# A change to a kernel

A Trainium2 kernel in Tile. Each change is traced through the code before it is run; then its result is given, and at the end why.

## The inputs

From the reference program:

~~~python
D_MODEL = 1024
BATCH = 1
SEQ = 512
DEPTH = 2
DEC_BATCH = 8
DEC_SEQ = 8
PAST_LEN = 4096
PAGE_SIZE = 128
N_MIXERS = 4
ALPHA = (2 * DEPTH) ** 0.25
BETA = (8 * DEPTH) ** -0.25
LN_EPS = 1e-5
RMS_EPS = 1e-5
S5_WIDTH = D_MODEL
S5_GROUP = 16
S5_GROUPS = S5_WIDTH // S5_GROUP
S5_STATE = 64
POOL_WIDTH = D_MODEL
POOL_WINDOWS = (2, 4, 8, 16)
POOL_GROUP = POOL_WIDTH // len(POOL_WINDOWS)
POOL_BUF = max(POOL_WINDOWS) - 1
CMLP_WIDTH = D_MODEL
CMLP_CHUNK = 128
CMLP_HEADS = 4
CMLP_HEAD_DIM = CMLP_WIDTH // CMLP_HEADS
SSD_INNER = 2 * D_MODEL
SSD_HEAD_DIM = 64
SSD_HEADS = SSD_INNER // SSD_HEAD_DIM
SSD_STATE = 128
SSD_GROUPS = 4
SSD_CONV = 4
SSD_CHUNK = 128
SSD_CONV_DIM = SSD_INNER + 2 * SSD_GROUPS * SSD_STATE
SSD_PROJ = SSD_INNER + SSD_CONV_DIM + SSD_HEADS
PEER_HEADS = 8
PEER_NKEYS = 128
PEER_EXPERTS = PEER_NKEYS * PEER_NKEYS
PEER_TOPK = 16
PEER_QDIM = 256
PEER_HALF = PEER_QDIM // 2
PEER_BLOCK = 128
kernel_name = 'hybrid_s5_pool_gmlp_ssd_peer_step'
~~~

The reference program's inputs, by name, type and shape:

~~~text
x_prompt: float32 [1, 512, 1024]
x_sample: float32 [8, 8, 1024]
state_s5_re: float32 [8, 64, 64]
state_s5_im: float32 [8, 64, 64]
state_pool: float32 [8, 15, 1024]
state_ssd_conv: float32 [8, 3, 3072]
state_ssd: float32 [8, 32, 64, 128]
s5_w_in: float32 [1024, 1024]
s5_a_re: float32 [64, 64]
s5_a_im: float32 [64, 64]
s5_log_dt: float32 [64]
s5_b_re: float32 [64, 64, 16]
s5_b_im: float32 [64, 64, 16]
s5_c_re: float32 [64, 16, 64]
s5_c_im: float32 [64, 16, 64]
s5_d: float32 [1024]
s5_w_glu: float32 [1024, 1024]
s5_b_glu: float32 [1024]
s5_w_out: float32 [1024, 1024]
pool_w_in: float32 [1024, 1024]
pool_w_grp: float32 [4, 256, 256]
pool_scale: float32 [1024]
pool_w_out: float32 [1024, 1024]
cmlp_w_in: float32 [1024, 2048]
cmlp_b_in: float32 [2048]
cmlp_ln_g: float32 [1024]
cmlp_ln_b: float32 [1024]
cmlp_w_s: float32 [4, 128, 128]
cmlp_b_s: float32 [4, 128]
cmlp_w_out: float32 [1024, 1024]
ssd_w_in: float32 [1024, 5152]
ssd_conv_w: float32 [4, 3072]
ssd_conv_b: float32 [3072]
ssd_dt_bias: float32 [32]
ssd_a_log: float32 [32]
ssd_d: float32 [32]
ssd_norm_g: float32 [2048]
ssd_w_out: float32 [2048, 1024]
ln1_g: float32 [2, 1024]
ln1_b: float32 [2, 1024]
ln2_g: float32 [2, 1024]
ln2_b: float32 [2, 1024]
peer_w_q: float32 [2, 1024, 2048]
peer_keys: float32 [2, 8, 2, 128, 128]
peer_u: float32 [2, 16384, 1024]
peer_v: float32 [2, 16384, 1024]
~~~

## The kernel

This version passes the check below. Parts that the changes do not touch are left out, as marked.

~~~python
from contextlib import ExitStack
import numpy as np
import concourse.bass as bass
import concourse.tile as tile
from concourse import mybir
F32 = mybir.dt.float32
F32R = mybir.dt.float32r
F16 = mybir.dt.float16
I32 = mybir.dt.int32
U32 = mybir.dt.uint32
AF = mybir.ActivationFunctionType
OP = mybir.AluOpType
X = mybir.AxisListType.X
PSUM = bass.MemoryType.PSUM
DRAM = bass.MemoryType.DRAM
D = 1024
KD = 8
SEQ = 512
NB = 8
TS = 64
NT = SEQ + TS
NC = 72
ND = 384
NX = 640
ALPHA = float(4.0 ** 0.25)
EPS = 1e-5
MAGIC = 12582912.0
GS = 16384.0
STEP = -1.0
NG = 12
CR0, CR, GC, PRE = -10.0, (4.5, 6.8), (2.0, 2.0), 1
NPO = 36
XB, WS, WG = 5, (3, 2), 3
PA, HB = 6, 3
SW = 0.55
BT, GB, HC = 1, 32, 2.0
GE, S3, S4 = 0.98, 90, 4
VL = (43, 44, 45)
ORDER = [a for a in range(128) if (a + 1) * NPO // 128 > a * NPO // 128]
ORDER += [a for a in range(128) if a not in ORDER]
OFF = [0, 16, 24, 29, 33, 36, 38, 40] + list(range(42, 50))
class Weights:
    def __init__(self, k, pool, srcs):
        self.k, self.pool, self.srcs = k, pool, srcs
        self.raw, self.hl = {}, {}
        self.nl = self.nh = self.ns = self.nu = 0
    def load(self, n):
        while self.nl < min(n, len(self.srcs)):
            src, nk = self.srcs[self.nl][:2]
            t = self.pool.tile([128, KD, 128], F32, name="wr", bufs=3)
            self.k.nc.sync.dma_start(t[:, :nk], src)
            self.raw[self.nl] = t[:, :nk]
            self.nl += 1
    def high(self, n):
        while self.nh < min(n, len(self.srcs)):
            self.load(self.nh + 1)
            nk = self.srcs[self.nh][1]
            h = self.pool.tile([128, KD, 128], F32R, name="wh", bufs=2)
            self.k.nc.scalar.activation(h[:, :nk], self.raw[self.nh], AF.Copy)
            self.hl[self.nh] = [h]
            self.nh += 1
    def split(self, n):
        self.high(n)
        while self.ns < min(n, len(self.srcs)):
            nk = self.srcs[self.ns][1]
            h, l = self.hl[self.ns][0], self.pool.tile([128, KD, 128], F32R, name="wl", bufs=2)
            e = self.k.nc.gpsimd if self.srcs[self.ns][2:] else self.k.nc.vector
            e.tensor_tensor(l[:, :nk], self.raw.pop(self.ns), h[:, :nk].bitcast(F32), op=OP.subtract)
            self.hl[self.ns].append(l)
            self.ns += 1
    def next(self, ahead=1):
        self.split(self.nu + 1)
        self.load(self.nu + 3)
        w = self.hl.pop(self.nu)
        self.nu += 1
        return w
    def next_raw(self):
        if self.nh > self.nu:
            return None
        self.load(self.nu + 3)
        w = self.raw.pop(self.nu)
        self.nu += 1
        self.nh = self.ns = self.nu
        return w
    def ahead(self, low=True):
        self.high(self.nu + 1)
        if low:
            self.split(self.nu + 1)
        self.load(self.nu + 3)
class Columns:
    def __init__(self, main):
        self.main, self.tail = main, None
    def __getitem__(self, i):
        p, k, cols = i
        a, b = cols.start or 0, cols.stop
        return self.main[p, k, a:b] if b <= ND else self.tail[p, k, a - ND:b - ND]
class K:
    def __init__(self, tc, I, O, dbg=None):
        self.tc, self.nc, self.I, self.O, self.dbg = tc, tc.nc, I, O, dbg or {}
        self.st, self.pre = {}, []
    def mm(self, out, lhsT, rhs, start, stop):
        self.nc.tensor.matmul(out, lhsT, rhs, start=start, stop=stop)
    def split(self, h, l, src):
        self.nc.scalar.activation(h, src, AF.Copy)
        self.nc.vector.tensor_tensor(l, src, h.bitcast(F32), op=OP.subtract)
    def pool(self, st, name, **kw):
        kw = dict(bufs=1, side="right", reuse_waits="tile") | kw
        return st.enter_context(self.tc.tile_pool(name=name, **kw))
    def ps(self):
        return self.psa.tile([128, 512], F32, name="pa")
    def psB(self):
        return self.psb.tile([128, 512], F32, name="pb")
    def run(self):
        with ExitStack() as ctx:
# ... lines 115 to 117 left out
            P = lambda name, bufs=1, **kw: ctx.enter_context(tc.tile_pool(name=name, bufs=bufs, **kw))
# ... lines 119 to 134 left out
    def consts(self):
        nc, c = self.nc, self.const
        V, G = nc.vector, nc.gpsimd
        it = c.tile([128, 128], I32, name="it")
        G.iota(it, pattern=[[1, 128]], base=0, channel_multiplier=-1)
        self.ident = c.tile([128, 128], F32, name="ident")
        V.tensor_scalar(self.ident, it, 0.0, None, op0=OP.is_equal)
        self.diag = c.tile([128, 16], F32, name="diag")
        V.tensor_scalar(it[:, :16], it[:, :16], 15, None, op0=OP.bitwise_and)
        V.tensor_scalar(self.diag, it[:, :16], 0.0, None, op0=OP.is_equal)
    def route_consts(self, c):
        nc = self.nc
        V, G = nc.vector, nc.gpsimd
        it2 = c.tile([128, 16], I32, name="it2")
        G.iota(it2, pattern=[[1, 16]], base=0, channel_multiplier=0)
        self.off = c.tile([128, 2, 16], F16, name="off")
        for r in range(16):
            G.memset(self.off[:, 0, r:r + 1], float(OFF[r]))
            G.memset(self.off[:, 1, r:r + 1], float(OFF[r] - (OFF[r - 1] if r else 0)))
        self.iota16 = c.tile([128, 16], F16, name="iota16")
        V.tensor_copy(self.iota16, it2)
    def passthrough(self):
        nc, I, O = self.nc, self.I, self.O
        Q = nc.sync
        z = self.zp.tile([128, 512], F32, name="zero")
# ... lines 160 to 172 left out
    def proj(self, outs, w, xh, xl, nk=KD, k0=0, ks=None):
        h, l = w
        for k in ks or range(nk):
            for i, (a, b) in enumerate(((h, xh), (h, xl), (l, xh))):
                for o, sl in outs:
                    self.mm(o, a[:, k, :], b[:, k0 + k, sl], k == 0 and i == 0, k == nk - 1 and i == 2)
    def exp_(self, out, x, p, tag):
        V = self.nc.vector
        n = x.shape[1]
        m, r, q = (p.tile([128, n], F32, name=f"{tag}{i}") for i in range(3))
        ti = p.tile([128, n], I32, name=f"{tag}i")
        yield V.tensor_scalar(r, x, 88.0, -87.0, op0=OP.min, op1=OP.max)
        yield V.tensor_scalar(m, r, 1.4426950408889634, MAGIC, op0=OP.mult, op1=OP.add)
        yield V.tensor_scalar(m, m, MAGIC, None, op0=OP.subtract)
        yield V.scalar_tensor_tensor(r, m, -0.693359375, r, op0=OP.mult, op1=OP.add)
        V.tensor_scalar(ti, m, 127.0, None, op0=OP.add)
        yield V.scalar_tensor_tensor(r, m, 2.12194440e-4, r, op0=OP.mult, op1=OP.add)
        V.tensor_scalar(ti, ti, 23, None, op0=OP.logical_shift_left)
# ... lines 191 to 193 left out
        yield V.scalar_tensor_tensor(out, q, 1.0, ti.bitcast(F32), op0=OP.add, op1=OP.mult)
    def sincos(self, sn, cs, ang, p):
        V = self.nc.vector
        n = ang.shape[1]
        m, r, z, s, c = (p.tile([128, n], F32, name=f"sc{i}") for i in range(5))
        yield V.tensor_scalar(m, ang, 0.15915494309189535, MAGIC, op0=OP.mult, op1=OP.add)
        yield V.tensor_scalar(m, m, MAGIC, None, op0=OP.subtract)
# ... lines 201 to 203 left out
        yield V.tensor_scalar(r, r, 0.5, None, op0=OP.mult)
        yield V.tensor_tensor(z, r, r, op=OP.mult)
# ... lines 206 to 213 left out
        V.scalar_tensor_tensor(s, s, 1.0, r, op0=OP.add, op1=OP.mult)
        yield V.scalar_tensor_tensor(c, c, -0.5, z, op0=OP.add, op1=OP.mult)
        V.scalar_tensor_tensor(cs, s, -2.0, s, op0=OP.mult, op1=OP.mult)
        yield V.tensor_scalar(c, c, 1.0, None, op0=OP.add)
        V.tensor_scalar(cs, cs, 1.0, None, op0=OP.add)
        yield V.scalar_tensor_tensor(sn, s, 2.0, c, op0=OP.mult, op1=OP.mult)
    def s5(self):
        tc, nc, I, O = self.tc, self.nc, self.I, self.O
        V, G, A, S = nc.vector, nc.gpsimd, nc.scalar, nc.sync
# ... lines 223 to 226 left out
        small = lambda n: p2.tile([128, 64], F32, name=n)
        ldt, lr, li = small("ldt"), small("lr"), small("li")
        A.dma_start(ldt, I["ldt"]); A.dma_start(lr, I["lam_r"]); A.dma_start(li, I["lam_i"])
        b1, b2, c1, c2 = (p2.tile([128, 64, 16], F32, name=k) for k in ("b1", "b2", "c1", "c2"))
        xH = p2.tile([128, KD, NT], F32R, name="x0H"); xL = p2.tile([128, KD, NT], F32R, name="x0L")
        xraw = {}
        def xload(k):
            xraw[k] = p2.tile([128, NT], F32, name="xraw", bufs=XB)
            S.dma_start(xraw[k], I["xT0"][:, k, :])
# ... lines 236 to 239 left out
        PW = p0.tile([128, 9, 2, 64], F32, name="PW")
        CL = p1.tile([128, 64, 9, 16], F32, name="CL")
        BT = LB.enter_context(tc.tile_pool(name="s5t", bufs=1, reuse_waits="tile")).tile([128, 64, 128], F32, name="BT")
        bb = p1.tile([128, 64, 16], F32, name="bb")
        U8 = p1.tile([128, 64, NC], F32, name="U8")
        tg = p2.tile([128, 4, 9, 16], F32, name="tg")
        bc = lambda a: a[:, :, None].to_broadcast([128, a.shape[1], 16])
        def cmul(E, outr, outi, ar, ai, b_r, b_i, t):
            E.tensor_tensor(outr, ar, b_r, op=OP.mult)
            E.tensor_tensor(t, ai, b_i, op=OP.mult)
            E.tensor_tensor(outr, outr, t, op=OP.subtract)
            E.tensor_tensor(outi, ar, b_i, op=OP.mult)
            E.tensor_tensor(t, ai, b_r, op=OP.mult)
            E.tensor_tensor(outi, outi, t, op=OP.add)
        def powered(E, jobs, a, b, last):
            def args(e, w):
                n, k = e.stop - e.start, len(range(9)[w])
                sh = [128, n, k, 16]
                pw = [PW[:, w, r, e].rearrange("p s e -> p e s")[:, :, :, None].to_broadcast(sh) for r in range(2)]
                return pw, [t[:, e, None, :].to_broadcast(sh) for t in (a, b)]
# ... lines 260 to 266 left out
        def params():
# ... lines 268 to 285 left out
            for _ in ex:
                pass
            V.memset(PW[:, 0, 0, :], 1.0)
            V.memset(PW[:, 0, 1, :], 0.0)
# ... lines 290 to 292 left out
            tmp = p2.tile([128, 4, 8, 16], F32, name="BL", bufs=4).rearrange("p a b c -> p a (b c)")[:, :, :64]
# ... lines 294 to 302 left out
            def taps(E, e0, t):
                e = slice(e0, e0 + 4)
                powered(E, [(CL[:, e], t, e, slice(0, 9))], c1, c2, OP.subtract)
# ... lines 306 to 319 left out
            for h in range(2):
                e = slice(32 * h, 32 * h + 32)
                BL = p2.tile([128, 4, 8, 16], F32, name="BL", bufs=4)
# ... lines 323 to 330 left out
            def turn(q, BL):
                for i in range(2):
                    o = self.psB()
                    for a in range(4):
                        nc.tensor.transpose(o[:, 128 * a:128 * a + 128], BL[i][:, a].rearrange("p s j -> p (s j)"), self.ident)
                    e = 8 * q + 4 * i
                    A.activation(BT[:, e:e + 4, :].rearrange("p a b -> p (a b)"), o, AF.Copy)
            last = None
            for q in range(8):
                BL, tb = ([p2.tile([128, 4, n, 16], F32, name=k, bufs=m)[:, :, :8] for _ in range(2)] for k, n, m in (("BL", 8, 4), ("tb", 9, 2)))
# ... lines 341 to 348 left out
            for e0 in range(4 * NG, 64, 4):
                taps(V, e0, p2.tile([128, 4, 9, 16], F32, name="tb", bufs=2))
# ... lines 351 to 364 left out
        du = self.dram.tile([D, NT], F32, name="du")
        duv = du.rearrange("(g j) (s c) -> s j g c", j=16, s=8)
        for m in range(KD):
# ... lines 368 to 371 left out
            uT = p2.tile([128, NT], F32, name="xraw", bufs=XB)
# ... lines 373 to 381 left out
        for _ in par:
            pass
        R2.close()
        p2 = self.pool(R2, "s5d")
        HS = p2.tile([128, 73, 2, 32], F32, name="HS")
        SS = p2.tile([128, 8, 2, 32], F32, name="SS")
        S.dma_start(HS[:, :8].rearrange("p a b c -> p (a b c)"), I["h0"])
        G.memset(HS[:, 8], 0.0)
        dk = p2.tile([128, 32], F32, name="dk"); dm = p2.tile([128, 32, 16], F32, name="dm")
# ... lines 391 to 393 left out
        Tb = [p3.tile([128, 16, 128], F32, name=f"T{q}") for q in range(3)]
        for q in range(3):
            G.memset(Tb[q], 0.0)
        def toeplitz(q):
            BR = p3.tile([128, 2, 8, 4, 16], F32, name="BR")
# ... lines 399 to 401 left out
            KT = p3.tile([128, 8, 128], F32, name="KT", bufs=2)
# ... lines 403 to 425 left out
        H2 = self.pool(R4, "s5h").tile([128, 73, 2, 32], F32, name="H2")
        AP = p2.tile([128, 8, 2, 2, 32], F32, name="AP")
        tap = p2.tile([128, 4, 32], F32, name="tap")
# ... lines 429 to 439 left out
        def swap(sl):
            for ri in range(2):
                for par in range(2):
                    d, s = H2[64 * ri:64 * ri + 64, sl, par], HS[64 * par:64 * par + 64, sl, ri]
                    if ri == par:
                        A.activation(d, s, AF.Copy)
                    else:
                        S.dma_start(d, s)
        def steps(jobs):
            ws = []
            for dst, h, si, a1, a2 in jobs:
                n = h.shape[1]
                hr = h[:, :, ::-1, :]
                w1, w2 = (p2.tile([128, 8, 2, 32], F32, name=k, bufs=2) for k in ("w1", "w2"))
# ... lines 454 to 463 left out
        H = HS[:, 9:].rearrange("p (b r) k g -> p b r k g", r=8)
# ... lines 465 to 474 left out
        dy = self.dram.tile([D, 8, NC], F32, name="dy")
        gp_ = L0.enter_context(tc.tile_pool(name="s5g", bufs=1, reuse_waits="tile"))
        gg = gp_.tile([128, KD, NT], F32, name="gg")
        bgl = gp_.tile([128, KD], F32, name="bgl")
        HF = gp_.tile([128, 9, 2, 32], F32, name="HF")
        S.dma_start(bgl, I["s5_b_glu"])
        yT = {}
        def yload(m, p, n=2):
            yT[m] = p.tile([128, NT], F32, name="yT", bufs=n)
            S.dma_start(yT[m], dy[128 * m:128 * m + 128].rearrange("d t c -> d (t c)"))
        def gelu(m):
            A.activation(gg[:, m, :], yT.pop(m), AF.Gelu_apprx_tanh)
# ... lines 487 to 508 left out
                        gp = g0 // 2 + a
                        self.mm(o[par][64 * h:64 * h + 64, NC * a:NC * a + NC],
                                CL[:, 32 * par + gp, 1 + 4 * h:5 + 4 * h, :].rearrange("p t i -> p (t i)"),
                                H2[:, :NC, par, gp], True, True)
            for par in range(2):
                ys = U8[:, g0 + par:g0 + 8:2, :]
                V.tensor_tensor(ys, ys, o[par][:, :4 * NC].rearrange("p (a c) -> p a c", a=4), op=OP.add)
            if g0 % 16 == 8:
                gs = slice(g0 - 8, g0 + 8)
                for m in range(max(0, g0 // 8 - 3), min(g0 // 8 - 1, 4)):
                    yload(m, gp_)
                    if m < 2:
                        gelu(m)
                for t in range(8):
                    (S if t % 2 else G).dma_start(dyv[t][:, gs, :], U8[16 * t:16 * t + 16, gs, :])
        for st in (R4, R3, R2, R1, R0):
            st.close()
        per = self.per = self.ctx.enter_context(tc.tile_pool(name="per", bufs=1, side="right", reuse_waits="tile"))
        self.x34 = per.tile([128, 2, D], F32, name="x34")
        self.xH, self.xL = (Columns(per.tile([128, KD, ND], F32R, name=n)) for n in ("xH", "xL"))
        self.x_tile()
        self.tails()
        oH, oL = self.xH, self.xL
        pw = self.pool(R0, "s5w")
        p5 = L1.enter_context(tc.tile_pool(name="s5f", bufs=1, reuse_waits="tile"))
        gH = p5.tile([128, KD, NT], F32R, name="gH"); gL = p5.tile([128, KD, NT], F32R, name="gL")
        for m in range(KD):
            if m in (0, 2):
                yload(m + 4, p5, 4)
                yload(m + 5, p5, 4)
            if m >= 2:
                gelu(m)
            self.split(gH[:, m], gL[:, m], gg[:, m, :])
            if m == 1:
                self.W.split(self.W.nu + 2)
        self.route_consts(per)
        def states():
            hf = HF.rearrange("p a r g -> p (a r) g")
            for a0, n in ((0, 2), (2, 4), (6, 4), (10, 4), (14, 4)):
                o = self.psB()
                for a in range(n):
                    nc.tensor.transpose(o[:32, 128 * a:128 * a + 128], hf[:, a0 + a, :], self.ident)
                hT = p5.tile([32, 4, 128], F32, name="hT", bufs=2)
                A.activation(hT[:, :n, :].rearrange("p a b -> p (a b)"), o[:32, :128 * n], AF.Copy)
                for a in range(n):
                    nm = "s5_re" if a % 2 == 0 else "s5_im"
                    dst = O[nm + "_p"][0] if a0 == 0 else O[nm + "_s"][(a0 + a - 2) // 2]
                    G.dma_start(dst.rearrange("(g r) p -> g (r p)", r=2), hT[:, a, :])
                yield
        def gate(m, o):
            s_ = p5.tile([128, 8, NC], F32, name="sg", bufs=2)
            for q in range(2):
                A.activation(s_[:, 4 * q:4 * q + 4, :].rearrange("p a b -> p (a b)"), o[q][:, :288], AF.Sigmoid, bias=bgl[:, m:m + 1])
            og = p5.tile([128, NC, 8], F32, name="og", bufs=2)
            V.tensor_tensor(og.rearrange("p c s -> p s c"), gg[:, m, :].rearrange("p (s c) -> p s c", s=8), s_, op=OP.mult)
            ogf = og.rearrange("p c s -> p (c s)")
            for c in (slice(0, ND), slice(ND, SEQ)):
                self.split(oH[:, m, c], oL[:, m, c], ogf[:, TS + c.start:TS + c.stop])
            self.split(oH[:, m, SEQ:NX].rearrange("p (r t) -> p r t", r=2), oL[:, m, SEQ:NX].rearrange("p (r t) -> p r t", r=2),
                       ogf[:, None, :TS].to_broadcast([128, 2, TS]))
        last = None
        for m in range(KD):
            outs = lambda o: [(o[q][:, :288], slice(288 * q, 288 * q + 288)) for q in range(2)]
            if m < 2:
                if m == 0:
                    first = [(self.W.next(), [self.ps(), self.ps()]) for _ in range(2)]
                    for ks in (range(2), range(2, 4), range(4, 6)):
                        for w, o in first:
                            self.proj(outs(o), w, gH, gL, ks=ks)
                w, o = first[m]
                self.proj(outs(o), w, gH, gL, ks=range(6, KD))
            else:
                w, o = self.W.next(), [self.ps(), self.ps()]
                self.proj(outs(o), w, gH, gL)
            self.W.ahead()
            if last:
                gate(*last)
            last = (m, o)
            if m == 1:
                self.x_load(I["x0"])
                self.out_load(I["w_out"], 0, pw)
                fin = states()
            if m > 1:
                next(fin, None)
            if m == 6:
                self.out_split(WS[0], pw)
        gate(*last)
        L1.close()
        L0.close()
        self.out_proj(0)
        R0.close()
    def x_tile(self):
        self.x012 = self.per.tile([128, 3, D], F32, name="x012")
    def tails(self):
        for t, n in ((self.xH, "xHt"), (self.xL, "xLt")):
            t.tail = self.per.tile([128, KD, NX - ND], F32R, name=n)
    def X(self, tt):
        return self.x012[:, tt] if tt < 3 else self.x34[:, tt - 3]
    def x_load(self, src):
        self.nc.sync.dma_start(self.x012, src[:, :3])
        self.nc.sync.dma_start(self.x34, src[:, 3:])
    def x_store(self, dst):
        self.nc.sync.dma_start(dst[:, :3], self.x012)
        self.nc.sync.dma_start(dst[:, 3:], self.x34)
    def out_load(self, wsrc, layer, p):
        def part(i):
            t = p.tile([128, 512], F32, name="wor", bufs=6)
            self.nc.sync.dma_start(t, wsrc[i // KD, i % KD])
            return t
        parts = [part(i) for i in range(6)]
        ln = self.ln_load("ln1", layer, *(p.tile([128, D], F32, name=n) for n in ("gain", "bias")))
        self.wo = part, parts, ln, {}, p
    def out_split(self, n, p):
        part, parts, ln, hl, _ = self.wo
        while len(hl) < min(n, 16):
            i = len(hl)
            h = p.tile([128, 512], F32R, name=f"woh{i}")
            l = p.tile([128, 512], F32R, name=f"wol{i}")
            self.split(h, l, parts[i])
            hl[i] = (h, l)
            if len(parts) < 16:
                parts.append(part(len(parts)))
    def out_proj(self, layer):
        nc, I = self.nc, self.I
        oH, oL = self.xH, self.xL
        st = ExitStack()
        p = self.pool(st, f"wo{layer}")
        part, parts, ln, hl, _ = self.wo
        def res(tt):
            for half in range(2):
                o = self.ps()
                for k in range(KD):
                    self.out_split(8 * half + k + 3, p)
                    h, l = hl[8 * half + k]
                    a, b = oH[:, k, 128 * tt:128 * tt + 128], oL[:, k, 128 * tt:128 * tt + 128]
                    self.mm(o, a, h, k == 0, False)
                    self.mm(o, a, l, False, False)
                    self.mm(o, b, h, False, k == KD - 1)
                xs = self.X(tt)[:, 512 * half:512 * half + 512]
                yield nc.vector.scalar_tensor_tensor(xs, xs, ALPHA, o, op0=OP.mult, op1=OP.add)
                yield self.stats(tt, half, p)
        self.norms(res, ln, p, lambda tt: None, True, False)
        if f"x1_{layer}" in self.dbg:
            self.x_store(self.dbg[f"x1_{layer}"])
        st.close()
    def ln_load(self, name, layer, gain, bias):
        nc, I = self.nc, self.I
        nc.sync.dma_start(gain, I[name + "_g"][layer:layer + 1, :].to_broadcast([128, D]))
        nc.sync.dma_start(bias, I[name + "_b"][layer:layer + 1, :].to_broadcast([128, D]))
        return gain, bias
    def stats(self, tt, half, p):
        if half == 0:
            self.st[tt] = p.tile([128, 2, 6], F32, name=f"st{tt}")
        self.nc.vector.bn_stats(self.st[tt][:, half, :], self.X(tt)[:, 512 * half:512 * half + 512])
    def layer_norm(self, tt, ln, p):
        V = self.nc.vector
        x = self.X(tt)
        v = p.tile([128, 5], F32, name="rs", bufs=2)
        ve, y, t, mv = v[:, 0:1], v[:, 1:2], v[:, 2:3], v[:, 3:5]
        yield V.bn_aggr(mv, self.st.pop(tt))
        yield V.tensor_scalar(ve, mv[:, 1:2], EPS, -0.5, op0=OP.add, op1=OP.mult)
        yi = y.bitcast(I32)
        yield V.scalar_tensor_tensor(x, x, mv[:, 0:1], ln[0], op0=OP.subtract, op1=OP.mult)
        yield V.tensor_scalar(yi, ve.bitcast(I32), 1, None, op0=OP.arith_shift_right)
        yield V.tensor_scalar(yi, yi, -1, 0x1ef759df, op0=OP.mult, op1=OP.add)
        for _ in range(3):
            yield V.scalar_tensor_tensor(t, y, ve, y, op0=OP.mult, op1=OP.mult)
            yield V.scalar_tensor_tensor(y, t, 1.5, y, op0=OP.add, op1=OP.mult)
        yield V.scalar_tensor_tensor(x, x, y, ln[1], op0=OP.mult, op1=OP.add)
    def early(self, a, b):
        w, o = self.W.next(), self.ps()
        self.proj([(o[:, :b - a], slice(a, b))], w, self.xH, self.xL)
        self.pre.append((w, o, a, b))
        if len(self.pre) == 1:
            self.W.ahead()
    def projected(self):
        if self.pre:
            w, o, a, b = self.pre.pop(0)
            c, d = (b, NX) if a == 0 else (0, a)
            outs = [(self.ps()[:, :d - c], slice(c, d))]
            self.proj(outs, w, self.xH, self.xL)
            outs.insert(0 if a == 0 else 1, (o[:, :b - a], slice(a, b)))
        else:
            outs = [(self.ps()[:, :b - a], slice(a, b)) for a, b in ((0, ND), (ND, NX))]
            self.proj(outs, self.W.next(), self.xH, self.xL)
        return outs
    def norms(self, res, ln, p, then, transposed, beside, tiles=range(5), rows=(), cols=(3, 0, ND)):
        prev = iter(())
        def rest(tt):
            yield from self.layer_norm(tt, ln, p)
            then(tt)
            if transposed:
                yield from self.transpose_x(tt)
        def done():
            if rows:
                self.tails()
            for tt in rows:
                yield from self.transpose_x(tt)
        if transposed:
            prev = done()
        for _ in res(tiles[0]):
            pass
        for tt in tiles:
            a, b = rest(tt), res(tt + 1) if tt < tiles[-1] else iter(())
            for i, _ in enumerate(a):
                if beside:
                    next(b, None)
                if i in (0, 5, 7):
                    next(prev, None)
                if i == 11:
                    break
            for _ in b:
                pass
            for _ in prev:
                pass
            if transposed and cols[0] <= tt < cols[0] + 2:
                self.early(*cols[1:])
            prev = a
        for _ in prev:
            pass
    def transpose_x(self, tt):
        cols = slice(128 * tt, 128 * tt + 128)
        q = []
        for k0 in (0, 4):
            q.append(self.psB())
            for k in range(4):
                self.nc.tensor.transpose(q[-1][:, 128 * k:128 * k + 128], self.X(tt)[:, 128 * (k0 + k):128 * (k0 + k) + 128], self.ident)
            self.nc.scalar.activation(self.xH[:, k0:k0 + 4, cols], q[-1].rearrange("p (k t) -> p k t", k=4), AF.Copy)
        yield
        for k0, o in zip((0, 4), q):
            h = self.xH[:, k0:k0 + 4, cols]
            yield self.nc.vector.tensor_tensor(self.xL[:, k0:k0 + 4, cols], o.rearrange("p (k t) -> p k t", k=4), h.bitcast(F32), op=OP.subtract)
    def pool_mixer(self):
        tc, nc, I, O = self.tc, self.nc, self.I, self.O
        V, G, A, S = nc.vector, nc.gpsimd, nc.scalar, nc.sync
        st, st2 = ExitStack(), ExitStack()
        po_ = self.pool(st, "pmo")
        oH, oL = self.xH, self.xL
        sc = po_.tile([128, KD], F32, name="sc")
        S.dma_start(sc, I["pool_scale"])
        p = self.pool(st2, "pm")
        cp = p.tile([128, KD, 16 + SEQ], F32, name="cp")
        cs = p.tile([128, KD, NB, 24], F32, name="cs")
        sp = p.tile([128, KD, NB, 15], F32, name="sp")
        ci = p.tile([128, 16], I32, name="ci")
        G.iota(ci, pattern=[[1, 16]], base=1, channel_multiplier=0)
        S.dma_start(sp, I["pool_st"])
        S.dma_start(O["pool_s"][:, 0:7, :], I["state_pool"][:, 8:15, :])
        G.memset(cp[:, :, :16], 0.0)
        G.memset(cs[:, :, :, 0:1], 0.0)
        G.tensor_copy(cs[:, :, :, 1:16], sp)
        cf = p.tile([128, 16], F32, name="cf")
        rc = p.tile([128, 4, 16], F32, name="rc")
        V.tensor_copy(cf, ci)
        for g in range(4):
            V.tensor_scalar(rc[:, g, :], cf, float(2 << g), None, op0=OP.min)
        V.reciprocal(rc, rc)
        pH = p.tile([128, KD, NT], F32R, name="pH"); pL = p.tile([128, KD, NT], F32R, name="pL")
        def windows(g, m0, nm):
            ms, out = slice(m0, m0 + nm), []
            for buf, n, dst0 in ((cp, SEQ, 0), (cs, 8, SEQ)):
                sh = [128, 2, 16 + SEQ] if buf is cp else [128, 2, NB, 24]
                src, cut = buf[:, ms], lambda t, a, b: t[:, :, a:b] if buf is cp else t[:, :, :, a:b]
                cur = src
                for j in range(g + 1):
                    d = 1 << j
                    lo = 16 - ((2 << g) - (2 << j))
                    nx = p.tile(sh, F32, name=f"win{dst0}", bufs=2)[:, :nm]
                    V.tensor_tensor(cut(nx, lo, 16 + n), cut(cur, lo, 16 + n), cut(cur, lo - d, 16 + n - d), op=OP.add)
                    cur = nx
                po = p.tile([128, 2, n] if buf is cp else [128, 2, NB, n], F32, name=f"po{dst0}", bufs=2)[:, :nm]
                V.scalar_tensor_tensor(po, cut(cur, 16, 16 + n), 1.0 / (2 << g), cut(src, 16, 16 + n), op0=OP.mult, op1=OP.subtract)
                if buf is cp:
                    t = p.tile([128, 2, 16], F32, name="po16", bufs=2)[:, :nm]
                    V.tensor_tensor(t, cur[:, :, 16:32], rc[:, g:g + 1, :].to_broadcast([128, nm, 16]), op=OP.mult)
                    V.tensor_tensor(po[:, :, :16], t, src[:, :, 16:32], op=OP.subtract)
                else:
                    po = po.rearrange("p m b t -> p m (b t)")
                w_ = n if buf is cp else TS
                sp_ = pH[:, ms, dst0:dst0 + w_], pL[:, ms, dst0:dst0 + w_], po
                out.append(lambda sp_=sp_: self.split(*sp_))
            return out
        late = []
        for m in range(KD):
            outs = self.projected()
            self.W.ahead()
            (a, _), (b, _) = outs
            A.activation(cp[:, m, 16:16 + ND], a, AF.Copy)
            A.activation(cp[:, m, 16 + ND:], b[:, :SEQ - ND], AF.Copy)
            A.activation(cs[:, m, :, 16:], b[:, SEQ - ND:NT - ND].rearrange("p (b t) -> p b t", b=NB), AF.Copy)
            for f in late:
                f()
            late = windows(m // 2, m - 1, 2) if m % 2 and m < 7 else windows(3, 6, 1) if m == 6 else []
        def rows():
            for sample, n in ((False, 16), (True, TS)):
                row = p.tile([TS, D], F32, name="row", bufs=1)
                for h in range(2):
                    o = self.ps()
                    for a in range(4):
                        m = 4 * h + a
                        t = cp[:, m, SEQ:]
                        if sample:
                            t = p.tile([128, TS], F32, name="rt", bufs=2)
                            G.tensor_copy(t.rearrange("p (b t) -> p b t", b=NB), cs[:, m, :, 16:])
                        nc.tensor.transpose(o[:n, 128 * a:128 * a + 128], t, self.ident)
                    A.activation(row[:n, 512 * h:512 * h + 512], o[:n, :], AF.Copy)
                if not sample:
                    S.dma_start(O["pool_p"][0], row[1:16, :])
                else:
                    for b in range(NB):
                        S.dma_start(O["pool_s"][b, 7:15, :], row[8 * b:8 * b + 8, :])
        self.out_load(I["pw_out"], 1, po_)
        for m in range(KD):
            if m == WG:
                late = windows(3, 7, 1)
            if m == 5:
                for f in late:
                    f()
            if m == 6:
                rows()
                self.out_split(WS[1], po_)
            w = self.W.next()
            o = [self.ps(), self.ps()]
            self.proj([(o[0][:, :ND], slice(0, ND)), (o[1][:, :NT - ND], slice(ND, NT))], w, pH, pL, nk=2, k0=2 * (m // 2))
            self.W.ahead()
            s_ = sc[:, m:m + 1]
            for t, c in ((o[0][:, :ND], slice(0, ND)), (o[1][:, :SEQ - ND], slice(ND, SEQ))):
                A.activation(oH[:, m, c], t, AF.Copy, scale=s_)
                V.scalar_tensor_tensor(oL[:, m, c], t, s_, oH[:, m, c].bitcast(F32), op0=OP.mult, op1=OP.subtract)
            o2 = o[1][:, None, SEQ - ND:NT - ND].to_broadcast([128, 2, TS])
            h2, l2 = (t[:, m, SEQ:NX].rearrange("p (r t) -> p r t", r=2) for t in (oH, oL))
            A.activation(h2, o2, AF.Copy, scale=s_)
            V.scalar_tensor_tensor(l2, o2, s_, h2.bitcast(F32), op0=OP.mult, op1=OP.subtract)
        st2.close()
        self.out_proj(1)
        st.close()
    def peer(self, layer):
        tc, nc, I = self.tc, self.nc, self.I
        V, G, A, S = nc.vector, nc.gpsimd, nc.scalar, nc.sync
        st, rt, rk, rq, ct, lg = (ExitStack() for _ in range(6))
        pg = self.pool(st, "pg")
        gidx = pg.tile([128, 192], I32, name="gidx")
        ggate = pg.tile([128, 192], F32, name="ggate")
        acc = pg.tile([128, 2, D], F32, name="acc")
        pgr = []
        gs = self.gather(layer, pg, pgr, gidx, ggate, acc)
        GD = self.dram.tile([8, 128, 128, 32], F32, name=f"GD{layer}")
        SD = self.dram.tile([128, 128, ND], F32, name=f"SD{layer}")
        XD = self.dram.tile([128, 3, D], F32, name=f"XD{layer}")
        p2 = self.pool(rt, "pr2")
        S.dma_start(XD, self.x012)
        xT = self.per.tile([128, KD, ND], F32, name="x012")
        G.tensor_tensor(xT, self.xH.main.bitcast(F32), self.xL.main.bitcast(F32), op=OP.add)
        pr = self.pool(rk, "pr")
        it = pr.tile([128, 128], I32, name="it")
        G.iota(it, pattern=[[1, 128]], base=0, channel_multiplier=0)
        self.iota8 = p2.tile([128, 128, 8], F16, name="iota8")
        A.activation(self.iota8, it[:, :, None].to_broadcast([128, 128, 8]), AF.Copy)
        tops_ = [[pr.tile([128, 2, 5, 4, 16] if q < 2 else [128, 5, 8, 16], dt, name=f"{n}{q}") for q in (0, 2)]
                 for n, dt in (("tv", F32), ("ti", U32))]
        tv, ti = (lambda tt, c, t=t: t[0][:, c // 4, tt, c % 4] if c < 8 else t[1][:, tt, c - 8] for t in tops_)
        LG = ExitStack()
        kept, pv, pe2, place, Gt, vraw = {}, [], [], [], {}, {}
        def begin():
            pv.append(self.pool(LG, "pv", side="left"))
            return pv[0]
        def ending(i):
            if i in VL:
                vload(VL.index(i))
        self.gready, self.half, self.scored = False, 0, 0
        ps2 = self.pool(rk, "st2")
        bg = self.routing(tops_, p2, pr, ps2, rk, gidx, ggate, GD, kept, begin, ending)
        pq = self.pool(rq, "pq")
        keys = {}
        self.zp = pq
        def kload(q):
            keys[q] = pq.tile([128, 4, 128], F32, name="keys", bufs=2)
            S.dma_start(keys[q], I["keysT"][layer][:, 4 * q:4 * q + 4])
        kload(0)
        kload(1)
        def scores(c, q):
            o = [self.psB(), self.psB()]
            sc = pq.tile([128, 5, 128], F32, name="sc", bufs=3)
            for tt in range(5):
                d = o[tt // 4][:, 128 * (tt % 4):128 * (tt % 4) + 128]
                self.mm(d, q[:, 128 * tt:128 * tt + 128], keys[c // 4][:, c % 4, :], True, True)
            A.activation(sc[:, :4].rearrange("p a b -> p (a b)"), o[0], AF.Copy)
            A.activation(sc[:, 4], o[1][:, :128], AF.Copy)
            return sc
        def tops(c, sc):
            self.top16([(sc[:, tt], tv(tt, c), ti(tt, c)) for tt in range(5)])
        prev = prev2 = None
        for c in range(16):
            outs = self.projected()
            self.W.ahead()
            if layer == 0:
                next(self.pt, None)
            if prev:
                s_ = (c - 1, scores(c - 1, prev))
                if c % 4 == 0 and c < 12:
                    kload(c // 4 + 1)
            q = pq.tile([128, NX], F32, name="q", bufs=2)
            for o, cols in outs:
                A.activation(q[:, cols], o, AF.Copy)
            if prev2:
                tops(*prev2)
                self.scored = c - 2
                for _ in range(PA):
                    if self.half or next(bg) == STEP:
                        break
            prev2 = s_ if prev else None
            prev = q
        s_ = (15, scores(15, prev))
        tops(*prev2)
        tops(*s_)
        self.scored = 15
        rq.close()
        pgr.append(self.pool(lg, "grow", side="left"))
        NA = 4
        def gtile(a):
            if a // NA not in Gt:
                t = place[0][:, D * (a // NA % 2):D * (a // NA % 2) + D].rearrange("p (k a t) -> p k a t", k=8, t=32)
                a0 = a // NA * NA
                S.dma_start(t.rearrange("p k a t -> p k (a t)"), GD[:, :, a0:a0 + NA, :].rearrange("k b a t -> b k (a t)"))
                Gt[a // NA] = t
            return Gt[a // NA][:, :, a % NA, :]
        def vload(n):
            if n < 128 and n not in vraw:
                t = pv[0].tile([128, D], F32, name="vr", bufs=3)
                S.dma_start(t, I[f"peer_v{layer}"][128 * n:128 * n + 128, :])
                vraw[n] = t
                if n > 2:
                    gtile(n)
        pulled, nsteps = 0, 384
        credit, gcredit, done = CR0, 0.0, False
        NP, last = 0, None
        def spill():
            n, o = last
            g = p2.tile([128, ND], F32, name="g", bufs=2)
            A.activation(g, o[:, :ND], AF.Gelu_apprx_tanh)
            A.dma_start(SD[ORDER[n]], g)
        while not done or NP < NPO:
            credit += CR[len(pv)]
            o = self.psB() if pv else self.ps()
            w = self.W.next_raw()
            if w is None:
                self.proj([(o[:, :ND], slice(0, ND))], self.W.next(), self.xH, self.xL)
            else:
                for k in range(KD):
                    self.mm(o[:, :ND], w[:, k, :], xT[:, k, :], k == 0, k == KD - 1)
            if last:
                spill()
            last = (NP, o)
            NP += 1
            if self.gready:
                gcredit += GC[len(pv)]
            while gcredit >= 1:
                next(gs, None)
                gcredit -= 1
                credit -= 1.25
                pulled += 1
            while credit > 0 and not done:
                c = next(bg, None)
                if c is None:
                    done = True
                elif c == STEP:
                    break
                else:
                    credit -= c
        self.W.ahead()
        spill()
        print('NP', NP, pulled)
        before = pulled
        rt.close()
        pe = self.pool(ct, "pe")
        pe2.append(self.pool(ct, "pe2"))
        place.append(self.per.tile([128, 3 * D], F32, name="x012"))
        gtile(0)
        ab = [self.ps() for _ in range(6)]
        spilled = set(ORDER[:NP])
        seq = [("s" if a in spilled else "f", a) for a in range(128)]
        sraw, vhl = {}, {}
        nsd = 0
        def gload(n):
            nonlocal nsd
            if n < 128 and seq[n][0] == "s" and seq[n][1] not in sraw:
                g = place[0][:, 2 * D + ND * (nsd % 2):2 * D + ND * (nsd % 2) + ND]
                nsd += 1
                S.dma_start(g, SD[seq[n][1]])
                sraw[seq[n][1]] = g
        def vsplit(n):
            if n < 128 and n not in vhl:
                h = pe.tile([128, D], F32R, name="vh", bufs=2)
                l = pe.tile([128, D], F32R, name="vl", bufs=2)
                self.split(h, l, vraw[n])
                vhl[n] = (h, l)
        def sstep():
            w = self.W.next()
            o = self.psB()
            self.proj([(o[:, :ND], slice(0, ND))], w, self.xH, self.xL)
            self.W.ahead()
            g = pe.tile([128, ND], F32, name="g", bufs=PRE + 1)
            A.activation(g, o[:, :ND], AF.Gelu_apprx_tanh)
            return g
        def weights(n, g, between=lambda: None):
            a = seq[n][1]
            v = g.rearrange("p (k t) -> p k t", k=12)
            V.tensor_tensor(v[:, :8], v[:, :8], gtile(a), op=OP.mult)
            V.tensor_tensor(v[:, 8], v[:, 8], kept[1][a // 64][:, a % 64], op=OP.mult)
            V.tensor_tensor(v[:, 9:], v[:, 9:], kept[0][:, :, a], op=OP.mult)
            wh = pe2[0].tile([128, ND], F32R, name="wwh", bufs=2); wl = pe2[0].tile([128, ND], F32R, name="wwl", bufs=2)
            A.activation(wh, g, AF.Copy)
            between()
            V.tensor_tensor(wl, g, wh.bitcast(F32), op=OP.subtract)
            return wh, wl
        def pull(most):
            nonlocal pulled
            while most and pulled < min(nsteps, before + (nsteps - before) * share / (total * GE)):
                next(gs)
                pulled += 1
                most -= 1
        def vprod(ns, ws):
            for tt in range(3):
                ts = slice(128 * tt, 128 * tt + 128)
                for n, (wh, wl) in zip(ns, ws):
                    h, l = vhl[n]
                    for i, (a, b) in enumerate(((wh, h), (wh, l), (wl, h))):
                        for q in range(2):
                            self.mm(ab[2 * tt + q], a[:, ts], b[:, 512 * q:512 * q + 512], n == 0 and i == 0, n == 127 and i == 2)
        for n in range(3):
            vload(n)
            if n < 2:
                gload(n)
        fr = {}
        fn = [n for n in range(128) if seq[n][0] == "f"]
        nxt = PRE if fn[0] < 2 else 0
        share, total = 0.0, SW * NP + 128 - NP
        for n in fn[:nxt]:
            fr[n] = sstep()
        vsplit(0)
        wt = weights(0, fr.pop(0) if seq[0][0] == "f" else sraw.pop(seq[0][1]))
        ln = [kept[0][:, q, :32].rearrange("p a t -> p (a t)") for q in range(2)]
        out = lambda tt: None if layer == 0 else S.dma_start(self.O["y"][:, tt], self.X(tt))
        def ffn(tt):
            for h in range(2):
                xs = self.X(tt)[:, 512 * h:512 * h + 512]
                o = ab[2 * tt + h] if tt < 3 else acc[:, tt - 3, 512 * h:512 * h + 512]
                yield V.scalar_tensor_tensor(xs, xs, ALPHA, o, op0=OP.mult, op1=OP.add)
                yield self.stats(tt, h, pe)
        def tile3():
            yield from ffn(3)
            self.ln_load("ln2", layer, *ln)
            yield
            yield
            yield from self.layer_norm(3, ln, pe)
            out(3)
        def tile4():
            t = pgr[0].tile([128, D], F32, name="grow", bufs=5)
            for q in range(2):
                S.dma_start(t[64 * q:64 * q + 64], acc[64 - 64 * q:128 - 64 * q, 1])
            for _ in range(S4):
                yield
            yield V.scalar_tensor_tensor(t, self.X(4), ALPHA, t, op0=OP.mult, op1=OP.add)
            yield V.tensor_tensor(self.X(4), t, acc[:, 1], op=OP.add)
            for h in range(2):
                yield self.stats(4, h, pe)
            yield from self.layer_norm(4, ln, pe)
            out(4)
        three, four = tile3(), None
        for n in range(128):
            vload(n + 3)
            gload(n + 2)
            vsplit(n + 1)
            if nxt < len(fn) and fn[max(0, nxt - PRE + 1)] <= n + 2:
                fr[fn[nxt]] = sstep()
                nxt += 1
            if n < 126:
                vprod((n,), (wt,))
            share += SW if seq[n][0] == "s" else 1.0
            if n + 1 < 128:
                kind, a = seq[n + 1]
                old, wt = wt, weights(n + 1, fr.pop(n + 1) if kind == "f" else sraw.pop(a), lambda: pull(BT))
            if n == 126:
                self.x_tile()
                for tt in range(3):
                    S.dma_start(self.x012[:, tt], XD[:, tt])
                vprod((126, 127), (old, wt))
            pull(nsteps)
            if pulled == nsteps and four is None:
                for _ in gs:
                    pass
                four = tile4()
            if pulled > 257 + GB and n >= S3:
                next(three, None)
            if four:
                for _ in range(S4):
                    next(four, None)
        for g in (three, four):
            for _ in g:
                pass
        self.norms(ffn, ln, pe, out, layer == 0, True, range(3), (3, 4), (0, ND, NX))
        if f"x2_{layer}" in self.dbg:
            self.x_store(self.dbg[f"x2_{layer}"])
        ct.close()
        LG.close()
        lg.close()
        st.close()
    def top16(self, sets):
        V = self.nc.vector
        for s, v, i in sets:
            V.max(v[:, 0:8], s)
        for s, v, i in sets:
            V.max_index(i[:, 0:8], v[:, 0:8], s)
        for s, v, i in sets:
            V.match_replace(s, v[:, 0:8], s, -3.0e38)
        for s, v, i in sets:
            V.max(v[:, 8:16], s)
        for s, v, i in sets:
            V.max_index(i[:, 8:16], v[:, 8:16], s)
    def routing(self, tops, p, pr, p2, rk, gidx, ggate, GD, kept, begin, ending):
        nc = self.nc
        V, A, S = nc.vector, nc.scalar, nc.sync
        st = ExitStack()
        out = [pr.tile([128, 5, 128], F32, name=n) for n in ("i1", "i2", "gate")]
        tv, ti = tops
        for g in range(2):
            while self.scored < 4 * g + 3:
                yield STEP
            yield from self.stage2(tv[0][:, g], ti[0][:, g], p2, [t[:, :, 32 * g:32 * g + 32] for t in out])
        self.half = 1
        yield 0.0
        unit = lambda ts: self.stage2(tv[1][:, ts], ti[1][:, ts], p2, [t[:, ts, 64:] for t in out])
        i1, i2, gate = out
        yield from unit(slice(3, 5))
        for u in range(2):
            f = p2.tile([128, 128], F32, name="idf")
# ... lines 1145 to 1155 left out
        iT = p.tile([128, 2, ND], F16, name="iT")
        gT = p.tile([128, 2, ND], F16, name="gT")
# ... lines 1158 to 1173 left out
        stgs = kept[0] = begin().tile([128, 3, 128, 32], F32, name="stg")
        bcs = lambda t, i: t[:, :, None, 8 * i:8 * i + 8].to_broadcast(sh)
        def hots(i):
            t = ph.tile([128, 3, 128, 8], F16, name="BA", bufs=HB)
            V.tensor_tensor(t[:, 0::2], self.iota8[:, None].to_broadcast(sh), bcs(iT, i), op=OP.is_equal)
            return t
        def gated(i, t):
            V.tensor_tensor(t[:, 1:], t[:, 2:].to_broadcast(sh), bcs(gT, i), op=OP.mult)
        ready = []
        for i in range(47 + HB):
# ... lines 1184 to 1188 left out
            if j >= 0:
                if j % 4 == 0:
                    if j // 4 == 8:
                        kept[1] = [self.per.tile([128, 64, 32], F32, name=n) for n in ("xHt", "xLt")]
# ... lines 1193 to 1213 left out
    def stage2(self, tv, ti, p, out):
        nc = self.nc
        V, A = nc.vector, nc.scalar
        nt, nh = tv.shape[1], tv.shape[2] // 2
        n8 = nt * nh
        T = lambda n, w, dt=F32: p.tile([128, 10, w], dt, name=n)[:, :n8]
        v = tv.rearrange("p t (h s) k -> p (t h) s k", s=2)
        ids = p.tile([128, 10, 2, 16], F16, name="ids")[:, :n8]
# ... lines 1222 to 1245 left out
        rep, hot, prod = (p.tile([128, 10, 16, 16], F16, name=k)[:, :n8] for k in ("rep", "hot", "prod"))
# ... lines 1247 to 1251 left out
        def total(t, o):
            n = 16
            while n > 2:
                n //= 2
                V.tensor_tensor(t[:, :, :, :n], t[:, :, :, :n], t[:, :, :, n:2 * n], op=OP.add)
                yield 0.6 * x * n / 8
            V.tensor_tensor(o, *(flat(t[:, :, :, i]) for i in (0, 1)), op=OP.add)
# ... lines 1259 to 1264 left out
        V.tensor_tensor(b, jf, b, op=OP.subtract)
        V.tensor_reduce(sm, gt, axis=X, op=OP.add)
# ... lines 1267 to 1274 left out
        V.tensor_tensor(hot, rep, cb(self.iota16), op=OP.is_equal)
# ... lines 1276 to 1279 left out
    def gather(self, layer, p, pr, gidx, ggate, acc):
        nc, I = self.nc, self.I
        V, A = nc.vector, nc.scalar
        act = p.tile([128, 192], F32, name="gact")
        def rows(table, u, j):
            t = pr[0].tile([128, D], F32, name="grow", bufs=5)
            nc.gpsimd.indirect_dma_start(out=t, out_offset=None, in_=table,
                                         in_offset=bass.IndirectOffsetOnAxis(ap=gidx[:, 128 * u + j:128 * u + j + 1], axis=0))
            return t
        def first(u, j):
            t = rows(I[f"peer_u{layer}"], u, j)
            V.scalar_tensor_tensor(t, t, 1.0, self.X(3 + u), op0=OP.mult, op1=OP.mult, accum_out=act[:, 128 * u + j:128 * u + j + 1])
        def second(u, j):
            t = rows(I[f"peer_v{layer}"], u, j)
            w = act[:, 128 * u + j:128 * u + j + 1]
            if j == 0:
                V.tensor_scalar(acc[:, u], t, w, None, op0=OP.mult)
            else:
                V.scalar_tensor_tensor(acc[:, u], t, w, acc[:, u], op0=OP.mult, op1=OP.add)
# ... lines 1299 to 1315 left out
def prep(inputs):
    a = {k: np.asarray(v) for k, v in inputs.items()}
    C = np.ascontiguousarray
    X = np.concatenate([a["x_prompt"][0], a["x_sample"].reshape(TS, D)], 0)
# ... lines 1320 to 1352 left out
OUTS = {
# ... lines 1354 to 1357 left out
def kernel(**inputs):
# ... lines 1359 to 1362 left out
    I = {n: nc.dram_tensor("in_" + n, v.shape, mybir.dt.from_np(v.dtype), kind="ExternalInput").ap() for n, v in arrays.items()}
    O = {n: nc.dram_tensor("out_" + n, v, F32, kind="ExternalOutput").ap() for n, v in OUTS.items()}
# ... lines 1365 to 1372 left out
~~~

## The check

Each version is built for the chip and then run in the instruction-level simulator with its race detector on. The run must end, and the outputs must be finite and agree with the reference within bounds. A version can fail by a data race, a semaphore race, a deadlock, NaN or inf, wrong values, a read of memory that it has not written, or a refusal by the build. The simulator fills memory that was never written with NaN and refuses most reads of bytes that still belong to an earlier tile. Tile gives a tile its slot at its first write; tiles of one tag take their slots in the order in which the code first writes them, while other ready work may be reordered; a deadlock over slots is found when the kernel is built. The race detector takes semaphore waits and drains, with what follows from them, as order. Queue order serves between TensorE's matmuls and transposes, except in the row-tile case below; on another engine it does not order a compute instruction's write after an earlier compute instruction's read, whatever the distance. It also counts as data races, when nothing orders them, two engines on one PSUM bank and 32-partition quadrant, reads included; two matmuls from different row tiles of one tiling mode into one bank and quadrant; and two Pool instructions in which different Q7 cores both read or both write the same 16 partitions, the cores being counted from each operand's start partition. A wait on an engine's compute instruction covers its earlier compute instructions. Most reads of SBUF or PSUM bytes last written under another tensor's name are refused, padding included.

## Change 1, to the kernel above

~~~diff
--- before.py
+++ after.py
@@ -666,14 +666,8 @@
         v = p.tile([128, 5], F32, name="rs", bufs=2)
         ve, y, t, mv = v[:, 0:1], v[:, 1:2], v[:, 2:3], v[:, 3:5]
         yield V.bn_aggr(mv, self.st.pop(tt))
-        yield V.tensor_scalar(ve, mv[:, 1:2], EPS, -0.5, op0=OP.add, op1=OP.mult)
-        yi = y.bitcast(I32)
+        yield V.tensor_scalar(y, mv[:, 1:2], EPS, -0.5, op0=OP.add, op1=OP.pow)
         yield V.scalar_tensor_tensor(x, x, mv[:, 0:1], ln[0], op0=OP.subtract, op1=OP.mult)
-        yield V.tensor_scalar(yi, ve.bitcast(I32), 1, None, op0=OP.arith_shift_right)
-        yield V.tensor_scalar(yi, yi, -1, 0x1ef759df, op0=OP.mult, op1=OP.add)
-        for _ in range(3):
-            yield V.scalar_tensor_tensor(t, y, ve, y, op0=OP.mult, op1=OP.mult)
-            yield V.scalar_tensor_tensor(y, t, 1.5, y, op0=OP.add, op1=OP.mult)
         yield V.scalar_tensor_tensor(x, x, y, ln[1], op0=OP.mult, op1=OP.add)
     def early(self, a, b):
         w, o = self.W.next(), self.ps()
@@ -977,7 +971,7 @@
                     credit -= c
         self.W.ahead()
         spill()
-        print('NP', NP, pulled)
+        pass
         before = pulled
         rt.close()
         pe = self.pool(ct, "pe")
~~~

### Trace

1. Hunk by hunk.
 - `layer_norm`: the writes to `ve`, the `yi` view, the shift, the magic subtraction and three Newton rounds go. One `V.tensor_scalar(y, mv[:, 1:2], EPS, -0.5, op0=OP.add, op1=OP.pow)` takes their place. It touches tile `rs` (bufs=2), columns 1 and 4. The generator's yields fall from 12 to 4.
 - `peer`: `print('NP', NP, pulled)` becomes `pass`; it touches no memory.

2. Arithmetic. Before, `ve = -0.5*(var+EPS)`, and each round was `t = y*ve*y; y = (t+1.5)*y`, the Newton step for (var+EPS)^-0.5 with positive y. The new operation gives (var+EPS)^-0.5 directly. Variance is not negative and EPS is 1e-5, so the base is positive and the result is at most about 316, finite. The final `(x, x, y, ln[1])` multiply-add is unchanged, so the values agree.

3. Are the operands legal and written? `mv` is `v[:, 3:5]`, written by `bn_aggr`; `y` is column 1, written before the last operation reads it. Columns 0 and 2 are never written now; their only readers were in the removed block. Input and output are fp32 SBUF tensors on VectorE with two immediates. The Trainium skill does not say whether `pow` is among the ALU operations, so acceptance of it by the builder remains an open risk.

4. Ordering of `bn_aggr` to `y` to the last `x` operation: Tile tracks these read-after-write pairs and emits the semaphores. The removed operations took only waits on `rs` columns with them. The `x` subtraction still stands between the two uses, with its own dependency through `x` and `mv`.

5. The yield count meets `norms`: `if i in (0, 5, 7)` and `if i == 11: break`. Earlier, i=11 was the final operation of `layer_norm`, so `then` and the transposes were held for the following tile. Now i=0..3 are the norm, and with `transposed` i=4,5,6 are the yields of `transpose_x`. The break is never met; `a` ends and `prev = a` is exhausted. Is any work lost? `then(tt)` and all of `transpose_x(tt)` run inside the loop, and leftover `prev` is drained by `for _ in prev`. Nothing is dropped.

6. `out_proj`, tt=0: `done()` with empty `rows` yields nothing. Tile 0 is normalized and transposed, then `res(1)` runs. At tt=3, `early(0, 384)` needs tiles 0 to 2, all already emitted. At tt=4 the second `early` follows. The last tile is transposed in its own trip. Only overlap is lost.

7. `peer(0)`, tt=0, with `rows=(3, 4)`. At i=0, `done()` calls `tails()` and writes two `pb` tiles, P1 and P2, for row tile 3. At i=4, tile 0 writes P3 and P4. At i=5 comes the subtraction from P3, then from P1; at i=6 from P4; P2's subtraction comes in the drain. The six `ab` banks leave at most two of eight banks for `pb`, so P3 waits for P1 and P4 for P2. Does that close a cycle?

8. P1 is released by its ScalarE copy and its subtraction, which need only P1 and `xH.tail`, and write `xL.tail`. P3's subtraction writes `xL.main`, another tile. P2's subtraction likewise needs nothing from P3 or P4. The subtractions of P1 and P2 are ready work while the P3 transposes lack a slot, and the scheduler may take ready work ahead. Row 4's P5 and P6 then wait on P3 and P4, whose readers are free by then. No dependency cycle is found, although emission order is now less friendly than it was.

9. `early(ND, NX)` at tt=0 still follows `for _ in prev`, so both tail tiles are written. Its `pa` slot comes from `ab[0]`, read out by `ffn(0)` before the loop.

10. `peer(1)`: `transposed` is false and `beside` true. Four trips of `a` pull the four yields of `ffn(tt+1)`; the rest of `b` is drained. `out(tt)` stores after the norm of its tile.

11. `tile3` and `tile4`: `ln_load` is still reached after the four `ffn(3)` yields, from n=90 at the earliest, while gates of a below 32 were last read by n=31. Shorter norms only end sooner, and both generators are drained before `norms`.

12. Weighing: arithmetic, initialization and generator drains close. The riskiest access is tile 0's write to P3 while P1 awaits its subtraction; `self.xL[:, k0:k0 + 4, cols]` going to a separate tail tile closes it. What remains is acceptance of `pow` and the scheduler's handling of P3. The forecast is a pass.

Verdict before the run: it passes the check (chance of passing: 66 in 100).

### Result

The version deadlocked.

~~~text
DeadlockException: Deadlock detected!
Tile pb_15738 (needed by I-15739, InstMatmult from kernel.py::729) is waiting for a slot of tag 'pb' (without tag= or offset=, a tile's tag is its name) of pool 'psb' (bufs=2); all of that tag's slots are held by pb_15719, pb_15725.
If the tiles on a line above must be live at the same time, raise bufs= for their tag or give some of them another tag.
  line 1359, in kernel: with tile.TileContext(nc) as tc:
~~~

## Trying a fix

The message says the third `pb` tile, pb_15738, needs a slot while pb_15719 and pb_15725 hold both. The trigger is the removal of eight yields from `layer_norm`: `norms` still counts `(0, 5, 7)` and `i == 11`. In `peer(0)`, tt=0, `i == 0` makes `done()` transpose row tile 3 into the two holders. With four norm yields, `i == 4` already transposes tile 0 into pb_15738; the seven numbers between are the norm's and `ffn(1)`'s instructions plus the `st1` tile. At `i == 5` VectorE gets pb_15738's subtraction before pb_15719's, whose release pb_15738 awaits. Step 8 expected reordering to resolve this. A repair is to emit both holders' subtractions before new transposes and break on the last norm yield; `norms` owns those counts, so it is mended there.

~~~diff
--- before.py
+++ after.py
@@ -708,7 +708,7 @@
                 if beside:
                     next(b, None)
-                if i in (0, 5, 7):
+                if i in (0, 1, 2):
                     next(prev, None)
-                if i == 11:
+                if i == 3:
                     break
             for _ in b:
~~~

The four norm yields now carry the transposes at 0 and the two subtractions at 1 and 2, and the loop breaks at 3, before `then` and `transpose_x`. Both `pb` tiles therefore have all their readers emitted before a third is written, as in the passing kernel. `ffn` still gets its four pulls. Leftover `prev` is drained as before. The remaining risk is the accuracy or handling of `pow` in the run, which the deadlock hid; a pass is likely. Chance of passing: 88 in 100.

The patched version was refused by the build.

~~~text
DOES NOT COMPILE: (TensorScalarPtr: I-2791)Source Kernel "kernel:"File "kernel.py",line 669 [INTERNAL_ERROR] [NCC_IXCG864] ISA check failed
 6# 0x0000560BAE5F359B in bin/walrus_driver
[cut]
~~~

### A second try, on top of the first

The first fault is gone: the slot deadlock no longer appears, and a fault it hid now shows. The build refuses I-2791, a `TensorScalarPtr`, at line 669 with "ISA check failed" (the rest of the message is cut). Counted from the hunk that starts at 666, line 669 is the `V.tensor_scalar` with `op0=OP.add, op1=OP.pow`. Printed calls of this instruction with `add` and `mult` built in the kernel above, so `pow` on VectorE is the likely refusal; step 3 left that open. A repair needs the root without `pow` on VectorE. The Trainium skill's ScalarE page recommends VectorE's reciprocal followed by a `Sqrt` ACTIVATE, with up to 58 ULP error measured. One Newton round restores accuracy. Four yields must remain, to match `norms`.

~~~diff
--- before.py
+++ after.py
@@ -667,6 +667,10 @@
         ve, y, t, mv = v[:, 0:1], v[:, 1:2], v[:, 2:3], v[:, 3:5]
         yield V.bn_aggr(mv, self.st.pop(tt))
-        yield V.tensor_scalar(y, mv[:, 1:2], EPS, -0.5, op0=OP.add, op1=OP.pow)
+        V.tensor_scalar(ve, mv[:, 1:2], EPS, -0.5, op0=OP.add, op1=OP.mult)
+        V.reciprocal(t, ve)
+        yield self.nc.scalar.activation(y, t, AF.Sqrt, scale=-0.5)
         yield V.scalar_tensor_tensor(x, x, mv[:, 0:1], ln[0], op0=OP.subtract, op1=OP.mult)
+        V.scalar_tensor_tensor(t, y, ve, y, op0=OP.mult, op1=OP.mult)
+        V.scalar_tensor_tensor(y, t, 1.5, y, op0=OP.add, op1=OP.mult)
         yield V.scalar_tensor_tensor(x, x, y, ln[1], op0=OP.mult, op1=OP.add)
     def early(self, a, b):
~~~

With `ve` equal to -0.5*(var+EPS), its reciprocal scaled by -0.5 is 1/(var+EPS), positive and at most about 1e5, so the root is finite and one Newton round tightens it. All operations are of documented kinds, and four yields still match `(0, 1, 2)` and 3. The new ScalarE step adds cross-engine waits that Tile emits, and no tile. Remaining risks are the handling of `Sqrt` beside the other activation functions and the routing's sensitivity to rounding; a pass is likely. Chance of passing: 85 in 100.

The patched version passed the check.

The run confirms that the deadlock and the refusal are gone; the patched version was not run on a chip. The two patches together cure both faults but give up the single `pow` operation, adding a ScalarE step. No run tested whether the Newton round is needed. Bare yields in `layer_norm` could have mended the order. "and break on the last norm yield" is no must: by count, pulls at 1 and 2 already empty both slots.

## Why change 1 failed

Tile first-writes the tiles of one tag in the code's order, and a slot is free only after its tile's last reader; a third tile of a two-slot tag that the code writes before either holder's last reader therefore gets a slot only if such a reader is run ahead of it, and here none was. Before the change twelve yields kept the readers first: the subtractions fell at 5 and 7 of `if i in (0, 5, 7)`, and `if i == 11: break` held tile 0's transposes back. Which link kept the ready-looking subtractions from running ahead is not printed.

The second fault is one of operations: the build accepts only what its ISA check admits for an instruction, and the VectorE `tensor_scalar` with `OP.pow` as `op1` did not pass here. The message names the line, not the operator; with `mult` in place of `pow`, and `ve` in place of `y`, the call passed.

On a chip. The build stops while the instructions are being ordered, so no program exists and nothing reaches a chip.

The trace in hindsight. Step 7 found the exact place and order, and step 8 dismissed it. It took "The subtractions of P1 and P2 are ready work" as proof that they would run before P3's first write, and step 12 let the separate `xL.tail` tile close the risk. Absence of a data dependency does not show that the scheduler places work traced after a blocked first write; step 12 itself left "the scheduler's handling of P3" open. Step 5 checked that no work was lost, but not that the order of last readers and first writes survived. Step 3's worry over `pow` was right as well: it was only the second stop, since the deadlock ended the build first. The patched version has no `pow`, so the numerical result of `pow` was never run.

To carry over. When a change alters the number of yields in a generator that others are interleaved with by index, re-count the trips and check that each tag's last readers still come, in the code's order, before the next first write that needs their slot. An operation new to an engine stays an open risk until the whole build and the run have passed.
